# A change to a kernel

A Trainium2 kernel in raw Bass. Each change is traced through the code before it is run; then its result is given, and at the end why.

## The inputs

From the reference program:

~~~python
D_MODEL = 2048
BATCH = 1
SEQ = 128
DEPTH = 1
DEC_BATCH = 1
DEC_SEQ = 512
PAST_LEN = 128
GRID_W = 64
N_MOD = 6
EPS = 1e-6
DN_HEADS = 8
DN_DK = 128
DN_DV = 128
DN_CHUNK = 64
CONV_K = 3
QK_W = DN_HEADS * DN_DK
V_W = DN_HEADS * DN_DV
GM_GROUPS = 8
GM_CH = 128
GM_WIDTH = GM_GROUPS * GM_CH
GM_CHUNK = 128
N_IN = 2 * QK_W + 2 * V_W + 4 * DN_HEADS + 2 * GM_WIDTH + 2 * D_MODEL
PEER_HEADS = 8
PEER_NKEYS = 128
PEER_EXPERTS = PEER_NKEYS * PEER_NKEYS
PEER_DKEY = 256
PEER_TOPK = 16
PEER_TOKEN_BLOCK = 128
kernel_name = "hybrid_deltanet_gmlp_peer_diffusion_step"
_drawn_inputs = setup_inputs
def setup_inputs(seed: int = 0) -> dict:
    key = jax.random.key(seed)
    ks = jax.random.split(key, 32)
    f32 = jnp.float32
    L, D = DEPTH, D_MODEL
    nrm = lambda k, shape, scale: jax.random.normal(k, shape, f32) * scale
    dt = jnp.exp(jax.random.uniform(ks[11], (L, 2, DN_HEADS), f32, np.log(1e-3), np.log(1e-1)))
    return {
        'x_prompt': nrm(ks[0], (BATCH, SEQ, D), 1.0),
        'x_sample': nrm(ks[1], (DEC_BATCH, DEC_SEQ, D), 1.0),
        'state_delta': nrm(ks[2], (DEC_BATCH, DEPTH, 2, DN_HEADS, DN_DK, DN_DV), DN_DK ** -0.5),
        'c': nrm(ks[3], (DEC_BATCH, D), 1.0),
        'c_ctx': nrm(ks[4], (D,), 1.0),
        'w_mod': nrm(ks[5], (L, D, N_MOD * D), D ** -0.5),
        'b_mod': nrm(ks[6], (L, N_MOD * D), 0.02),
        'norm_mix': 1.0 + nrm(ks[7], (L, D), 0.02),
        'w_in': nrm(ks[8], (L, D, N_IN), D ** -0.5),
        'conv_w': nrm(ks[9], (L, CONV_K, 2 * QK_W + V_W), CONV_K ** -0.5),
        'dn_a_log': jnp.log(jax.random.uniform(ks[10], (L, 2, DN_HEADS), f32, 1.0, 16.0)),
        'dn_dt_bias': dt + jnp.log(-jnp.expm1(-dt)),
        'dn_norm': 1.0 + nrm(ks[12], (L, DN_DV), 0.02),
        'gm_norm': 1.0 + nrm(ks[13], (L, GM_WIDTH), 0.02),
        'gm_w_s': nrm(ks[14], (L, GM_GROUPS, GM_CHUNK, GM_CHUNK), GM_CHUNK ** -0.5),
        'gm_b_s': 1.0 + nrm(ks[15], (L, GM_GROUPS, GM_CHUNK), 0.02),
        'w_branch_a': nrm(ks[16], (L, V_W, D), V_W ** -0.5),
        'w_branch_b': nrm(ks[17], (L, GM_WIDTH, D), GM_WIDTH ** -0.5),
        'w_out': nrm(ks[18], (L, D, D), D ** -0.5),
        'norm_ffn': 1.0 + nrm(ks[19], (L, D), 0.02),
        'peer_w_query': nrm(ks[20], (L, D, PEER_HEADS, PEER_DKEY), D ** -0.5),
        'peer_sub_keys': nrm(ks[21], (L, PEER_HEADS, 2, PEER_NKEYS, PEER_DKEY // 2), (PEER_DKEY // 2) ** -0.5),
        'peer_u': nrm(ks[22], (L, PEER_EXPERTS, D), D ** -0.5),
        'peer_v': nrm(ks[23], (L, PEER_EXPERTS, D), PEER_HEADS ** -0.5),
        'norm_final': 1.0 + nrm(ks[24], (D,), 0.02),
    }
def setup_inputs(seed=0):
    import zlib
    import numpy as np
    out = dict(_drawn_inputs(seed))
    spreads = {}
    factors = {'dn_norm': 22.505,
     'gm_norm': 20.016,
     'gm_b_s': 22.832,
     'norm_ffn': 10.89,
     'norm_final': 8.146}
    for name, (base, spread) in spreads.items():
        noise = np.random.default_rng([zlib.crc32(name.encode()), seed]).standard_normal(out[name].shape)
        drawn = base * np.exp(spread * noise) if base else spread * noise
        out[name] = __import__('jax').numpy.asarray(drawn.astype(out[name].dtype))
    for name, factor in factors.items():
        out[name] = (out[name] * factor).astype(out[name].dtype)
    return out
~~~

## The kernel

This version passes the check below. Parts that the changes do not touch are left out, as marked.

~~~python
import math
from contextlib import ExitStack
import numpy as np
import concourse.bass as bass
from concourse import mybir
from concourse.alu_op_type import AluOpType as ALU
ACT = mybir.ActivationFunctionType
AX_X = mybir.AxisListType.X
F32 = mybir.dt.float32
I32 = mybir.dt.int32
U32 = mybir.dt.uint32
P = 128
D = 2048
# ... lines 14 to 16 left out
LAT = NT - P
H = 8
HD = H * P
NMOD = 6
TOPK = 16
NKEYS = 128
EPS = 1e-6
COL = 512
TILE = 2048
LEVELS = 7
BIG = 1e30
LOWEST = -3.0e38
FULL = 4
FEW = 4
# ... lines 31 to 35 left out
DENSE = 224
SPARE = 2 * P - DENSE
PARTS = P // SPARE
HALF = 64
TOKENS = 8
# ... lines 41 to 47 left out
        self.engine, self.sem, self.count = engine, sem, 0
# ... lines 49 to 56 left out
def after(e, sem, n):
    if n > 0:
        e.wait_ge(sem, n)
def wide(ap, n):
    return ap.unsqueeze(2).to_broadcast([P, ap.shape[1], n])
# ... lines 62 to 70 left out
    t.tri = sb("tri", [2, P])
# ... lines 72 to 80 left out
    t.beta = sb("beta", [NB, 2 * H])
    t.log_decay = sb("log_decay", [NB, 2 * H])
# ... lines 83 to 86 left out
    t.ps = ctx.enter_context(nc.psum_tensor("ps", [P, 8, COL], F32))
# ... lines 88 to 111 left out
    t.rows, t.issued, t.held = 0, 0, 0
    c, l, p, r = (Store() for _ in range(4))
    at = lambda o, n: t.m[:, o:o + n]
    blocks = lambda ap, nb: ap.rearrange("p (b n) -> p b n", b=nb)
    tiled = lambda o, nt: at(o, KD * nt).rearrange("p (k n) -> p k n", k=KD)
    for g, first, nb in ((c, 0, 1), (l, 1, 4), (p, 1, 1), (r, 2, 3)):
        g.cond, g.first, g.nb, g.nt, g.ctx = min(first, 1), first, nb, nb * P, first == 0
# ... lines 119 to 122 left out
        g.heads = at(C, 3 * H * g.nt).rearrange("p (w n) -> p w n", n=g.nt)
# ... lines 124 to 188 left out
        mm = pe.matmul(out, weights[:, k * P:(k + 1) * P], x[:, k, :], start=(k == 0), stop=(k == chunks - 1))
# ... lines 190 to 192 left out
        mm = pe.matmul(out[32 * j:32 * j + 32, :], t.scond[:, k + j, :], weights[:, j * COL:(j + 1) * COL],
                       start=start, stop=stop, tile_position=(0, 32 * j))
# ... lines 195 to 230 left out
def take(t, counts, slots, base=0, extra=()):
    t.ids = [*range(base, base + slots), *extra]
    out, t.slots, t.held = [], len(t.ids), t.rows
    for n in counts:
        n = min(n, ROWS - t.rows)
        out.append(range(t.rows, t.rows + n))
        t.rows += n
    for e in range(max(t.held, t.issued), t.rows):
        place_row(t, e, t.ids[(e - t.held) % t.slots])
    return out
# ... lines 241 to 258 left out
def gather_until(pool, nc, t, a, stop):
    for e in range(t.issued, stop):
        after(pool, t.rows_used, t.freed[e])
        slot, full, _ = t.place[e]
        gather_row(pool, nc, t, a, e, slot, full)
    t.issued = max(t.issued, stop)
# ... lines 265 to 290 left out
def use_rows(dve, nc, t, rows):
    for e in rows:
        slot, full, landed = t.place[e]
        dve.wait_ge(full, landed)
        if turns(t, e):
            weigh(dve, nc, t, e)
        use_row(dve, nc, t, e, slot)
# ... lines 298 to 303 left out
def modulation(nc, t, a):
# ... lines 305 to 315 left out
    copied, turned, row_ps, row_read, rows_in = (t.sem("mo_" + n) for n in (
        "copied", "turned", "row_ps", "row_read", "rows_in"))
    x_done, sumsq, rstd, xn_done, biased = (t.sem("mo_" + n) for n in ("x_done", "sumsq", "rstd", "xn_done", "biased"))
    ss, root, inv = t.stat[:, 48:53], t.stat[:, 53:58], t.stat[:, 58:63]
    with nc.Block() as block:
# ... lines 321 to 399 left out
        def _(dve):
# ... lines 401 to 411 left out
            for b in range(1, NB):
                for i in range(2):
                    dve.wait_ge(row_ps, 2 * b + i - 1)
                    cols = x[b][:, i * COL:(i + 1) * COL]
# ... lines 416 to 433 left out
def mixer_input(nc, t, a):
    c, l = t.group[:2]
    x = t.normed
    turned, lat_read, ctx_read = (t.sem("mi_" + n) for n in ("turned", "lat_read", "ctx_read"))
    with nc.Block() as block:
# ... lines 439 to 452 left out
        def _(pe):
            for k in range(KD):
# ... lines 455 to 459 left out
                mm.then_inc(turned, 1)
# ... lines 461 to 464 left out
def qkv(nc, t, a, g, block):
    nt, nb, ctx = g.nt, g.nb, g.ctx
    h, heads = g.h, g.heads
# ... lines 468 to 473 left out
    beta, log_decay, beg, gl = (x[:, blocks, :] for x in (t.beta, t.log_decay, t.beg, t.g))
# ... lines 475 to 479 left out
    behind = take(t, [0] * tiles if ctx else [2] + [4, 5] * 10 + [4, 2, 0], 6)
# ... lines 481 to 490 left out
    def _(pool):
        for n in range(tiles):
            if ctx:
                mod_feed(pool, t, a, n)
            else:
                if 1 <= n <= normed:
                    pool.wait_ge(norm_step, 2 * n)
                    nc.gpsimd.tensor_tensor(heads[:, n - 1, :], s[(n - 1) % 2], norm, ALU.mult).then_inc(qk_done, 1)
# ... lines 499 to 502 left out
        nc.gpsimd.tensor_copy(t.gate_rows[:], gl[:, 0, 0:H].unsqueeze(2).to_broadcast([P, H, P])).then_inc(first_staged, 1)
# ... lines 504 to 556 left out
    def _(dve):
# ... lines 558 to 575 left out
        def last_product():
            dve.wait_ge(gates, 9)
            nc.vector.tensor_tensor(beg, beg, beta, ALU.mult).then_inc(gates, 1)
# ... lines 579 to 609 left out
    def _(act):
# ... lines 611 to 620 left out
        for n in range(tiles):
# ... lines 622 to 632 left out
            else:
                nc.scalar.activation(heads[:, n, :], y[n % 2], ACT.Silu).then_inc(silu_done, 1)
            gelu_rows(act, nc, t, behind[n])
            if n == q + 6 and not ctx:
                act.wait_ge(gates, 8)
                nc.scalar.activation(beg, log_decay, ACT.Exp).then_inc(gates, 1)
# ... lines 639 to 641 left out
            if n == q + 2:
                act.wait_ge(gates, 2)
                nc.scalar.activation(beta, raw[:, :, 0:16], ACT.Sigmoid)
                nc.scalar.activation(log_decay, beg, ACT.Abs).then_inc(gates, 1)
                act.wait_ge(gates, 3)
                nc.scalar.activation(log_decay, log_decay, ACT.Exp, scale=-1.0).then_inc(gates, 1)
                act.wait_ge(gates, 4)
                nc.scalar.activation(log_decay, log_decay, ACT.Ln, bias=1.0).then_inc(gates, 1)
        if ctx:
            mod_copy(act, nc, t, tiles // 4 - 1)
        if ctx:
            act.wait_ge(gates, 8)
            nc.scalar.activation(beg, log_decay, ACT.Exp).then_inc(gates, 1)
    t.tiles += tiles
def deltanet(nc, t, a, g, block):
    nb, ctx, heads, o_all = g.nb, g.ctx, g.heads, g.o_all
    r8 = t.m[:, RING:RING + 8192].rearrange("p (u h n) -> p u h n", u=8, h=H)
    pm, m_, mt, lev, kbe, wt = (r8[:, i] for i in (0, 1, 2, slice(3, 5), 5, 6))
    e8 = t.m[:, E:E + 4096].rearrange("p (u h n) -> p u h n", u=4, h=H)
    more = t.m[:, g.more:g.more + 5 * HD].rearrange("p (u h n) -> p u h n", u=5, h=H)
    kd, vn = e8[:, 0], e8[:, 1]
    qd, qk = [e8[:, 2], e8[:, 3]], [r8[:, 7], more[:, 0]]
    x_, xt = [more[:, 1], more[:, 2]], [more[:, 3], more[:, 4]]
    gb = t.gate_rows[:]
    nmask = g.d(4096, 1792).rearrange("p (r l n) -> p r l n", r=2, l=LEVELS)
    above = g.d(5888, 256).rearrange("p (r n) -> p r n", r=2)
    below = g.d(6144, 256).rearrange("p (r n) -> p r n", r=2)
    st, st2 = (g.d(o, HD).rearrange("p (h n) -> p h n", h=H) for o in (6400, 7424))
    tail = t.stat[:, 0:8]
# ... lines 671 to 677 stand in the diff
        return t.ps[:, i:i + 2, :].rearrange("p u (h n) -> p (u h) n", h=4)
    def half(ap, u):
        return ap[:, 4 * u:4 * u + 4]
    def changed(ap, k, second):
        return ap.rearrange("p h (a t n) -> p h a t n", t=2, n=2 ** k)[:, :, :, second, :]
# ... lines 683 to 692 stand in the diff
    order = [(r, j, j if r == 0 else nb - 1 - j) for r in range(2) for j in range(nb)]
    def tokens(ap, b):
        return ap[:, :, b * P:(b + 1) * P]
    @block.sync
    def _(sp):
        if not ctx:
            sp.dma_start(t.h_rows, h_part).then_inc(h_out, 16)
        if ctx:
            sp.wait_ge(s["batch_done"], 1)
            sp.dma_start(a["new_state"][0].rearrange("h d e -> d h e"), st).then_inc(s["state_out"], 16)
        for r in range(2):
            if not ctx:
                after(sp, s["batch_done"], nb * r)
                sp.dma_start(st, a["state"][r].rearrange("h d e -> d h e")).then_inc(s["state_in"], 16)
# ... lines 707 to 713 stand in the diff
        load_tile(sp, t, a["w_z"], 2, 2)
        sp.wait_ge(s["vn_ps"], 4 * nb)
        load_tile(sp, t, a["w_z"], 3, 3)
        sp.wait_ge(s["s_ps"], 4 * nb)
        if ctx:
            sp.wait_ge(s["batch_done"], 2)
            sp.dma_start(a["new_state"][1].rearrange("h d e -> d h e"), st).then_inc(s["state_out"], 16)
            sp.wait_ge(s["state_out"], 32)
    @block.gpsimd
    def _(pool):
        def masked(n, r, k):
            if k > 2:
                pool.wait_ge(s["p_ps"], 12 * n + 2 * (k - 2))
            else:
                after(pool, s["p_ps"], 12 * (n - 1) + 2 * (k + 4))
            nc.gpsimd.tensor_tensor(lev[:, k % 2], mt, over(nmask[:, 1 - r, k], H),
                                    ALU.mult).then_inc(s["level_masked"], 1)
        def first_levels(n, r, j, b):
# ... lines 732 to 738 stand in the diff
                after(pool, s["state_out"], 16 * r)
                nc.gpsimd.memset(st, 0.0).then_inc(s["zeroed"], 1)
                pool.wait_ge(s["zeroed"], n + 1)
# ... lines 742 to 774 stand in the diff
            for h in range(H):
                mm = pe.matmul(bank(out + h // 4)[:, h % 4], lhs[:, h], rhs(h), start=True, stop=True)
            return mm
        def turned(out, ap):
            for h in range(H):
                mm = pe.transpose(bank(out + h // 4)[:, h % 4], ap[:, h], t.ident[:])
            return mm
        def half_products(out, u, lhs, rhs):
            for h in range(4 * u, 4 * u + 4):
                mm = pe.matmul(bank(out + u)[:, h % 4], lhs[:, h], rhs[:, h], start=True, stop=True)
            return mm
        def paired_products(out, u, lhs, rhs):
            for h in range(4 * u, 4 * u + 4):
                for j in range(2):
                    side = slice(64 * j, 64 * j + 64)
                    mm = pe.matmul(bank(out + u)[side, h % 4, side], lhs[:, h, side], rhs[:, h, side],
                                   start=True, stop=True, tile_position=(0, 64 * j))
            return mm
        def changed_products(side, u, lhs, rhs, k, second):
            pairs = P // 2 ** (k + 1)
            for h in range(4 * u, 4 * u + 4):
                for j in range(2):
                    rows = slice(64 * j, 64 * j + 64)
                    a = slice(pairs // 2 * j, pairs // 2 * (j + 1)) if 1 < k < LEVELS - 1 else slice(0, pairs)
                    mm = pe.matmul(compact(bank(2 + u), k, side)[rows, h % 4, a], lhs[:, h, rows],
                                   changed(rhs, k, second)[:, h, a], start=True, stop=True,
# ... lines 801 to 810 stand in the diff
            pe.wait_ge(s["diff_done"], 5 * n + 5)
            products(0, ks, lambda h: q[:, h]).then_inc(s["kq_ps"], 1)
# ... lines 813 to 832 stand in the diff
            if ctx:
                pe.wait_ge(s["zeroed"], n + 1)
            else:
                pe.wait_ge(s["state_in"], 16 * (r + 1))
            for u in range(2):
                pe.wait_ge(s["w_copied"], 2 * n + u + 1)
                for h in range(4 * u, 4 * u + 4):
                    pe.matmul(bank(2 + u)[:, h % 4], xt[n % 2][:, h], vn[:, h], start=True, stop=False)
                    mm = pe.matmul(bank(2 + u)[:, h % 4], wt[:, h], st[:, h], start=False, stop=True)
                mm.then_inc(s["vn_ps"], 1)
            pe.wait_ge(s["qd_done"], n + 1)
            if n + 1 < 2 * nb:
                pe.wait_ge(s["mt_copied"], 2 * n + 4)
            for u in range(2):
                pe.wait_ge(s["vn_copied"], 2 * n + u + 1)
                for h in range(4 * u, 4 * u + 4):
                    pe.matmul(bank(4 + u)[:, h % 4], qd[n % 2][:, h], st[:, h], start=True, stop=False)
                    mm = pe.matmul(bank(4 + u)[:, h % 4], qk[n % 2][:, h], vn[:, h], start=False, stop=True)
# ... lines 851 to 890 stand in the diff
                dve.wait_ge(s["exp_done"], 5 * n + 2 * u + 1)
                for h in range(4 * u, 4 * u + 4):
                    ins = nc.vector.scalar_tensor_tensor(
                        out=m_[:, h], in0=bank(6 + h // 4)[:, h % 4], scalar=gate(t.beta, r, b, h, 1),
                        in1=m_[:, h], op0=ALU.mult, op1=ALU.mult)
                ins.then_inc(s["m_done"], 1)
        def begin(n, r, j, b):
            x, y = x_[n % 2], xt[n % 2]
            dve.wait_ge(s["m_done"], 2 * n + 2)
            step.sig(nc.vector.tensor_tensor(x, m_, over(nmask[:, r, 0], H), ALU.mult))
            dve.wait_ge(s["exp_done"], 5 * n + 5)
            dve.wait_ge(s["kq_ps"], n + 1)
            nc.vector.tensor_tensor(qk[n % 2], banks(0), qk[n % 2], ALU.mult).then_inc(s["tok_done"], 1)
            step.sync()
            nc.vector.tensor_tensor(x, x, over(t.ident[:], H), ALU.add)
            dve.wait_ge(s["mt_copied"], 2 * n + 2)
            step.sig(nc.vector.tensor_tensor(y, mt, over(nmask[:, 1 - r, 0], H), ALU.mult))
# ... lines 908 to 958 stand in the diff
    @block.scalar
    def _(act):
# ... lines 961 to 980 stand in the diff
                for u in range(2):
                    act.wait_ge(s["p_ps"], 12 * n + 2 * (k - 1) + u + 1)
                    nc.scalar.activation(half(pm, u), bank(4 + u), ACT.Copy).then_inc(s["p_copied"], 1)
# ... lines 984 to 991 stand in the diff
            if n + 1 < 2 * nb:
                transposed(n + 1)
            for u in range(2):
                act.wait_ge(s["vn_ps"], 2 * n + u + 1)
                nc.scalar.activation(half(vn, u), bank(2 + u), ACT.Copy).then_inc(s["vn_copied"], 1)
def branches(nc, t, a, g, block):
    nt, nb, ctx, h, o = g.nt, g.nb, g.ctx, g.h, g.o_all
# ... lines 999 to 1001 left out
    staged = [g.d(4096 + (2 + i) * nt, nt).rearrange("p (b n) -> p b n", b=nb) for i in range(2)]
# ... lines 1003 to 1014 left out
    behind = take(t, [0] * (2 * H + 1) if ctx else [5, 4] * (H // 2) + [34] + [5] * (H - 2) + [4, 0], 4)
# ... lines 1016 to 1032 left out
    def _(pool):
        pool.wait_ge(t.batch_done, 2 * nb)
# ... lines 1035 to 1111 left out
    def _(dve):
        dve.wait_ge(t.batch_done, 2 * nb)
# ... lines 1114 to 1200 left out
    nt, nb, ctx, h, merged = g.nt, g.nb, g.ctx, g.h, g.merged
# ... lines 1202 to 1205 left out
    behind = take(t, [0] * KD if ctx else [2] * 5 + [1] * 9 + [0, 0] if nb == 1 else [10] * (KD - 3) + [8, 0, 0], 5)
# ... lines 1207 to 1295 left out
def merge_one(nc, t, a, g, block):
    ctx, h, merged = g.ctx, g.h, g.merged
    sig = [t.m[:, E + i * COL:E + (i + 1) * COL] for i in range(2)]
    row_part, other = t.m[:, E + 2 * COL:E + 3 * COL], t.m[:, E + 3 * COL:E + 4 * COL]
    behind = take(t, [0] * 16 if ctx else [2] * 5 + [1] * 9 + [0, 0], 5)
    m0 = 5 * H
    gate_done, part_done, sum_done, turned, merged_done, ahead = (t.sem("mo_" + n) for n in (
# ... lines 1303 to 1328 left out
    def _(pe):
        def turn(c):
# ... lines 1331 to 1334 left out
            mm.then_inc(turned, 1)
# ... lines 1336 to 1362 left out
    def _(act):
        def keep(c):
            act.wait_ge(turned, c + 1)
# ... lines 1366 to 1389 left out
    def _(dve):
        if not ctx:
            dve.wait_ge(t.mix_read, H)
        for c in range(4):
            for u, dst in ((0, row_part), (1, other)):
# ... lines 1395 to 1398 left out
                else:
                    after(dve, turned, c)
                nc.vector.tensor_tensor(dst, t.ps[:, 2 * u + 1, :], sig[u], ALU.mult).then_inc(part_done, 1)
                if not u:
                    use_rows(dve, nc, t, behind[4 * c])
                    use_rows(dve, nc, t, behind[4 * c + 1])
            dve.wait_ge(part_done, 2 * c + 2)
            nc.vector.tensor_tensor(row_part, row_part, other, ALU.add).then_inc(sum_done, 1)
            use_rows(dve, nc, t, behind[4 * c + 2])
            use_rows(dve, nc, t, behind[4 * c + 3])
# ... lines 1409 to 1413 left out
def output_projection(nc, t, a, g, block):
    nb, ctx, merged, x = g.nb, g.ctx, g.merged, g.x
    last = nb == 3
    part = g.part.rearrange("p (b n) -> p b n", b=nb)
    x2_in, gt_in, norm_in, bank_done, part_done, part_added, sq_done, scaled = (t.sem("op%d_%s" % (nb, n)) for n in (
# ... lines 1419 to 1425 stand in the diff
        fin_in, fin_step, fin_root, y_out = (t.sem("cf_" + n) for n in ("in", "step", "root", "y_out"))
        t.context_done, t.context_out = fin_step, y_out
    rstd, step, h2_done, ahead = (t.sem("ei%d_%s" % (nb, n)) for n in ("rstd", "scaled", "h2_done", "ahead"))
    ss4, one = ss, t.stat[:, 32:32 + nb]
    rows_in = [t.m[:, C + 10240:C + 10240 + D] if last and b == 0 else g.h2[:, b] for b in range(nb)]
# ... lines 1431 to 1434 left out
    def scaled_input(dve, b):
# ... lines 1436 to 1444 left out
        for k in range(3):
            cols = slice(k * COL, (k + 1) * COL)
            nc.vector.scalar_tensor_tensor(out=h2[:, cols], in0=h2[:, cols], scalar=ss1, in1=g.shift2[:, cols],
                                           op0=ALU.mult, op1=ALU.add).then_inc(h2_done, 1)
        cols = slice(3 * COL, D)
        nc.vector.scalar_tensor_tensor(out=h2[:, cols], in0=x[:, b, cols], scalar=ss1, in1=g.scale2[:, cols],
                                       op0=ALU.mult, op1=ALU.mult).then_inc(step, 1)
        dve.wait_ge(step, 2 * b + 2)
        nc.vector.tensor_tensor(h2[:, cols], h2[:, cols], g.shift2[:, cols], ALU.add).then_inc(h2_done, 1)
    def scaled_ahead(dve):
        dve.wait_ge(part_added, 3 * nb)
        for b in range(nb):
            for k in range(3):
                cols = slice(k * COL, (k + 1) * COL)
# ... lines 1459 to 1538 left out
    def _(dve):
# ... lines 1540 to 1557 left out
        for c in range(4):
            for b in range(nb):
# ... lines 1560 to 1566 left out
                if c == 3:
                    dve.wait_ge(part_done, 3 * nb + b + 1)
                    cols = x[:, b, c * COL:D]
                    nc.vector.tensor_tensor(cols, cols, part[:, b], ALU.add).then_inc(part_added, 1)
                use_rows(dve, nc, t, behind[nb * c + b + 1])
                if last and c == 3 and b:
                    scaled_input(dve, b - 1)
            if last and c == 1:
# ... lines 1575 to 1582 left out
    def _(pool):
        if last:
            gather_rows(pool, nc, t, a, behind, 0)
            pool.wait_ge(x2_in, 16 * nb)
        elif ctx:
            pool.wait_ge(t.ahead, t.loaded)
        for c in range(4):
            for b in range(nb):
                pool.wait_ge(part_done, nb * c + b + 1)
# ... lines 1592 to 1600 stand in the diff
    nb, x, h2t, rows_in, h2_done = g.nb, g.x, g.h2t, t.rows_in, t.h2_done
    turned, copied = (t.sem("ei%d_%s" % (nb, n)) for n in ("turned", "copied"))
    t.h2_copied = copied
    @block.scalar
    def _(act):
        t.root(act, nb - 1)
        for b in range(nb):
            act.dma_start(t.x_rows[g.first + b], x[:, b]).then_inc(t.x_spilled, 16)
        for b in range(nb):
            for k in range(4):
                act.wait_ge(turned, 4 * b + k + 1)
# ... lines 1612 to 1618 left out
    def _(pe):
        for b in range(nb):
            for k in range(KD):
# ... lines 1622 to 1627 left out
                if k % 4 == 3:
                    mm.then_inc(turned, 1)
def scores(nc, t, a, g, block):
    nb, nt, ctx, h2t = g.nb, g.nt, g.ctx, g.h2t
# ... lines 1632 to 1635 left out
    heads = lambda ap: ap.rearrange("p (b h k) -> p b h k", b=nb, h=H)
# ... lines 1637 to 1651 left out
    keys_in, query_done, score_ps, score_read, step_done, exp_done = (t.sem("sc%d_%s" % (nb, n)) for n in (
# ... lines 1653 to 1665 left out
    behind = take(t, [12, 3, 3, 2, 3, 3, 3, 2, 0] if nb == 3 else [0 if ctx else 4] + [0] * H, 4 if nb == 3 else 3)
# ... lines 1667 to 1679 left out
    def _(pool):
        def distances(pool, h):
            pool.wait_ge(spot_done, h + 1)
            nc.gpsimd.tensor_tensor(spot_at, spot_f, apart.to_broadcast([P, 2 * n5]), ALU.mult).then_inc(spread_step, 1)
            for u in range(2):
                nc.gpsimd.tensor_tensor(
                    key_at[:, u * n5:(u + 1) * n5].rearrange("p (b k) -> p b k", b=nb), keyf[h % 2][u],
                    steps.unsqueeze(1).to_broadcast([P, nb, TOPK]), ALU.add).then_inc(spread_step, 1)
            pool.wait_ge(spread_step, 5 * h + 5)
            after(pool, keys_done, h - 1)
            for u in range(2):
                cut = lambda ap: ap[:, u * n5:(u + 1) * n5].rearrange("p (b k) -> p b k", b=nb)
                nc.gpsimd.tensor_tensor(
                    far[h % 2][:, u * nb * 256:(u + 1) * nb * 256].rearrange("p (b k j) -> p b k j", b=nb, k=TOPK),
                    cut(key_at).unsqueeze(2).to_broadcast([P, nb, TOPK, TOPK]),
                    cut(spot_at).unsqueeze(3).to_broadcast([P, nb, TOPK, TOPK]), ALU.subtract).then_inc(spread_step, 1)
# ... lines 1696 to 1702 left out
        else:
            if spread:
# ... lines 1705 to 1707 left out
                nc.gpsimd.tensor_tensor(steps, t.iota, apart.to_broadcast([P, TOPK]), ALU.mult).then_inc(spread_step, 1)
# ... lines 1709 to 1743 left out
    def soften(act):
        act.wait_ge(exp_done, 1)
        nc.scalar.activation(g.best, g.best, ACT.Exp).then_inc(exp_done, 1)
# ... lines 1747 to 1767 left out
    def _(dve):
        step = Chain(dve, step_done)
        def top(n):
# ... lines 1771 to 1773 left out
            for b in range(nb):
                ins = nc.vector.max(value[u][:, b, 0:8], part(b))
# ... lines 1776 to 1778 left out
            for b in range(nb):
                ins = nc.vector.match_replace(out=rest[:, b], in_to_replace=value[u][:, b, 0:8],
                                              in_values=part(b), imm_value=LOWEST)
            ins.then_inc(score_read, 1)
            dve.wait_ge(score_read, n + 1)
            for b in range(nb):
                ins = nc.vector.max(value[u][:, b, 8:16], rest[:, b])
            step.step(ins)
            for b in range(nb):
                ins = nc.vector.max_index(where[:, b, 8:16], value[u][:, b, 8:16], rest[:, b])
            step.step(ins)
            step.step(nc.vector.tensor_copy(keyf[n // 2 % 2][u], where))
        def route(h):
            for lo, hi, w, o in ((0, FULL, TOPK, 0), (FULL, TOPK, FEW, FULL * TOPK)):
                n = hi - lo
                ins = nc.vector.tensor_tensor(
# ... lines 1795 to 1800 left out
            for b in range(nb):
                ins = nc.vector.max(best[:, b, 0:8], sums[:, b])
# ... lines 1803 to 1805 left out
            for b in range(nb):
                ins = nc.vector.match_replace(out=left[:, b], in_to_replace=best[:, b, 0:8], in_values=sums[:, b],
                                              imm_value=LOWEST)
            step.step(ins)
            for b in range(nb):
                ins = nc.vector.max(best[:, b, 8:16], left[:, b])
            step.step(ins)
            for b in range(nb):
                ins = nc.vector.max_index(spot[:, b, 8:16], best[:, b, 8:16], left[:, b])
# ... lines 1815 to 1822 left out
            first, second = spot_f[:, 0:n5], spot_f[:, n5:2 * n5]
            step.step(nc.vector.scalar_tensor_tensor(out=first, in0=by4, scalar=float(FULL - FULL * TOPK // FEW),
                                                     in1=by16, op0=ALU.add, op1=ALU.max))
            for out, w in ((down[0], TOPK), (down[1], FEW)):
                ins = nc.vector.scalar_tensor_tensor(out=out, in0=first, scalar=-float(w), in1=at, op0=ALU.mult,
                                                     op1=ALU.add)
            step.step(ins)
            ins = nc.vector.scalar_tensor_tensor(out=second, in0=down[1], scalar=float(FULL * FEW - FULL * TOPK),
# ... lines 1831 to 1838 left out
            ins = nc.vector.tensor_tensor(spots.rearrange("p (m j) -> p m j", j=TOPK),
# ... lines 1840 to 1842 left out
            for u in range(2):
                four = spots[:, u * nb * 256:(u + 1) * nb * 256].rearrange("p (b k j) -> p b k j", b=nb, k=TOPK)
                ins = nc.vector.tensor_tensor(
                    four, four, keyf[h % 2][u].unsqueeze(2).to_broadcast([P, nb, TOPK, TOPK]), ALU.mult)
            step.step(ins)
            for u in range(2):
                ins = nc.vector.tensor_reduce(
# ... lines 1850 to 1853 left out
        def nearest(h):
            dve.wait_ge(near_done, h + 1)
            for u in range(2):
                ins = nc.vector.tensor_reduce(
# ... lines 1858 to 1888 left out
def experts(nc, t, a, block):
    r = t.group[3]
    lead, spare, last = t.segments[1:]
# ... lines 1892 to 1895 left out
     aux_in, consts_in, fin_step, fin_root, y_done, folded, turned, joined, squared, norm_step, dense_out) = (
# ... lines 1897 to 1919 left out
    slot_of, fill, before, last_in, fills = [], [], [], [None] * 4, [0] * 4
# ... lines 1921 to 1947 left out
    behind = take(t, counts, 4)
# ... lines 1949 to 1952 left out
        return sum(TOKENS for at in starts[h] if at < s)
# ... lines 1954 to 1974 left out
        for k, rows in enumerate(behind):
# ... lines 1976 to 2225 left out
        def gate(h, s):
            g = group_at[h].get(s - 1)
            if g is not None:
                bank = t.ps[:, 2 + g % 2, :].rearrange("p (u i) -> p i u", u=TOKENS)
                cols = acts[:, :, TOKENS * g:TOKENS * (g + 1)]
                dve.wait_ge(gate_ps, GROUPS * h + g + 1)
                dve.wait_ge(act_done, HALF * h + s)
                nc.vector.tensor_tensor(cols[:, 0:s], bank[:, 0:s], cols[:, 0:s], ALU.mult)
                nc.vector.tensor_copy(cols[:, s:HALF], bank[:, s:HALF]).then_inc(gated, 1)
            n = settled(h, s)
            if n:
                dve.wait_ge(act_done, HALF * h + s + 1)
                dve.wait_ge(gated, gated_by[HALF * h + s] - 1)
                nc.vector.tensor_tensor(acts[:, s, 0:n], acts[:, s, 0:n], fresh[s % 2][:, 0:n],
                                        ALU.mult).then_inc(gated, 1)
# ... lines 2241 to 2366 left out
    tri = np.stack([i[:, None] <= i[None, :], i[:, None] >= i[None, :]], 1).astype(np.float32)
    lower = []
    for level in range(LEVELS):
        b = 2 ** level
        half = (i // b) % 2
        lower.append(-((i[:, None] // (2 * b) == i[None, :] // (2 * b)) & (half[:, None] == 1) & (half[None, :] == 0)).astype(np.float32))
    masks = np.stack([np.stack(lower), np.stack([m.T for m in lower])])
    strict = i[:, None] > i[None, :]
    above = np.stack([np.where(strict, 0, BIG), np.where(strict.T, 0, BIG)])
    below = np.stack([np.where(strict.T | (ident > 0), 0, -BIG), np.where(strict | (ident > 0), 0, -BIG)])
# ... lines 2377 to 2379 left out
    tokens = np.arange(LAT)
# ... lines 2381 to 2385 left out
    rows, cols = enc(tokens // 64).astype(np.float32), enc(tokens % 64).astype(np.float32)
# ... lines 2387 to 2392 left out
    at = np.cumsum([0, 3 * HD, HD, 4 * H, HD, HD, D, D])
# ... lines 2394 to 2436 left out
~~~

## The check

Each version is built for the chip and then run in the instruction-level simulator with its race detector on. The run must end, and the outputs must be finite and agree with the reference within bounds. A version can fail by a data race, a semaphore race, a deadlock, NaN or inf, wrong values, a read of memory that it has not written, or a refusal by the build. The simulator fills memory that was never written with NaN and refuses most reads of bytes that still belong to an earlier tile.

## Change 1, to the kernel above

~~~diff
--- before.py
+++ after.py
@@ -671,7 +671,7 @@
     h_part = t.m[:, HL + D:HL + 4 * D]
     h_out, h_in = t.sem("dn_h_out"), t.sem("dn_h_in")
     loads = 0 if ctx else 2 * nb - 1
-    behind = take(t, [4] * loads, 3, 6)
+    behind = take(t, [2] + [3] * (loads - 1) if loads else [], 3, 6)
     def bank(i):
         return t.ps[:, i, :].rearrange("p (h n) -> p h n", h=4)
     def banks(i):
@@ -683,10 +683,10 @@
     def compact(ap, k, side):
         return ap[:, :, side * 64:side * 64 + 64].rearrange("p h (a n) -> p h a n", n=2 ** k)
     s = {n: t.sem("dn_" + n) for n in (
-        "decay_ps", "gram_ps", "kq_ps", "ktok_ps", "vtok_ps", "mt_ps", "p_ps", "q_ps", "w_ps", "vn_ps",
+        "decay_ps", "gram_ps", "kq_ps", "ktok_ps", "vtok_ps", "mt_ps", "p_ps", "left_ps", "right_ps", "w_ps", "vn_ps",
         "o_ps", "s_ps",
         "staged", "zeroed", "state_scaled", "qd_done", "level_masked",
-        "diff_done", "m_done", "tok_done", "tok_read", "x_done", "x_step", "batch_done",
+        "diff_done", "m_done", "tok_done", "vtok_read", "ktok_read", "x_done", "xt_done", "x_step", "o_read", "batch_done",
         "er_done", "exp_done", "mt_copied", "p_copied", "w_copied", "vn_copied",
         "state_out", "state_in")}
     t.h_in, t.batch_done = h_in, s["batch_done"]
@@ -707,7 +707,7 @@
         if not ctx:
             sp.wait_ge(t.rows_used, behind[-1].stop)
             sp.dma_start(h_part, t.h_rows).then_inc(h_in, 16)
-        sp.wait_ge(s["q_ps"], 24 * nb)
+        sp.wait_ge(s["right_ps"], 24 * nb)
         load_tile(sp, t, a["w_z"], 0, 0)
         load_tile(sp, t, a["w_z"], 1, 1)
         sp.wait_ge(s["w_ps"], 4 * nb)
@@ -732,7 +732,7 @@
             pool.wait_ge(s["mt_copied"], 2 * n + 2)
             masked(n, r, 1)
             masked(n, r, 2)
-        def state(n, r, j, b):
+        def scale_state(n, r, j, b):
             last = P - 1 if r == 0 else 0
             after(pool, s["batch_done"], n)
             if ctx:
@@ -742,33 +742,34 @@
             elif j == 0:
                 pool.wait_ge(s["state_in"], 16 * (r + 1))
             pool.wait_ge(s["er_done"], n + 1)
-            q = qd[n % 2]
-            nc.gpsimd.tensor_tensor(st2, st, q[:, :, last:last + 1].to_broadcast([P, H, P]),
+            nc.gpsimd.tensor_tensor(st2, st, qd[n % 2][:, :, last:last + 1].to_broadcast([P, H, P]),
                                     ALU.mult).then_inc(s["state_scaled"], 1)
+        def scale_queries(n, r, j, b):
             pool.wait_ge(s["state_scaled"], n + 1)
-            nc.gpsimd.tensor_tensor(q, q, tokens(heads[:, 0:8], b), ALU.mult).then_inc(s["qd_done"], 1)
+            nc.gpsimd.tensor_tensor(qd[n % 2], qd[n % 2], tokens(heads[:, 0:8], b), ALU.mult).then_inc(s["qd_done"], 1)
         def stage(n, r, j, b):
             after(pool, s["decay_ps"], n)
             gl = t.g[:, g.first + b, 8 * r:8 * r + 8]
             nc.gpsimd.tensor_copy(gb, gl.unsqueeze(2).to_broadcast([P, H, P])).then_inc(s["staged"], 1)
         first_levels(0, *order[0])
         for n, at in enumerate(order):
-            state(n, *at)
+            r = at[0]
+            scale_state(n, *at)
+            masked(n, r, 3)
             if n + 1 < 2 * nb:
                 stage(n + 1, *order[n + 1])
-            for k in range(3, LEVELS):
-                masked(n, at[0], k)
-                if n == 0 and k == 3 and not ctx:
-                    pool.wait_ge(h_out, 16)
-                    gather_until(pool, nc, t, a, behind[0].start + 3)
-                if n < loads and (k == 3 and n or k == 4 and not n or k == 6):
-                    gather_until(pool, nc, t, a, min(behind[n].start + (5 if k == 6 else 4), t.rows))
+            for k in range(4, LEVELS):
+                masked(n, r, k)
+            scale_queries(n, *at)
+            if n == 0 and loads:
+                pool.wait_ge(h_out, 16)
+                gather_until(pool, nc, t, a, behind[0].start + 3)
+            elif n + 1 < loads:
+                gather_until(pool, nc, t, a, behind[n + 1].start + 2)
             if n + 1 < 2 * nb:
                 first_levels(n + 1, *order[n + 1])
-            if n < loads:
-                gather_until(pool, nc, t, a, min(behind[n].start + 6, t.rows))
-            if n < loads:
-                gather_until(pool, nc, t, a, min(behind[n].start + 7, t.rows))
+            if n + 1 < loads:
+                gather_until(pool, nc, t, a, behind[n + 1].stop)
     @block.tensor
     def _(pe):
         def products(out, lhs, rhs):
@@ -801,10 +802,12 @@
                                    tile_position=(0, 64 * j))
             return mm
         def decays(n, r, j, b):
+            after(pe, s["staged"], n)
+            after(pe, s["vtok_read"], n)
+            products(0, gb, lambda h: t.tri[:, r, :]).then_inc(s["decay_ps"], 1)
+        def gram(n, r, j, b):
             ks = tokens(heads[:, 8:16], b)
-            after(pe, s["staged"], n)
-            after(pe, s["tok_read"], n)
-            products(0, gb, lambda h: t.tri[:, r, :]).then_inc(s["decay_ps"], 1)
+            after(pe, s["ktok_read"], n)
             products(6, ks, lambda h: ks[:, h]).then_inc(s["gram_ps"], 1)
         def scores_of(n, r, j, b):
             q, ks = tokens(heads[:, 0:8], b), tokens(heads[:, 8:16], b)
@@ -813,20 +816,47 @@
         def turn_m(n, r, j, b):
             pe.wait_ge(s["m_done"], 2 * n + 2)
             turned(6, m_).then_inc(s["mt_ps"], 1)
-        def level(n, r, k):
+        def sub_products(n, k, u):
             pe.wait_ge(s["level_masked"], 6 * n + k)
+            pe.wait_ge(s["x_done"], 11 * n + 1 + (2 * (k - 2) + u + 1 if k > 1 else 0))
+            if k == 1:
+                after(pe, s["o_read"], 2 * (n - 1) + u + 1)
+            products_of = paired_products if 1 < k < LEVELS - 1 else half_products
+            products_of(4, u, lev[:, k % 2], x_[n % 2]).then_inc(s["p_ps"], 1)
+        def left_products(n, r, k, u):
+            pe.wait_ge(s["p_copied"], 12 * n + 2 * (k - 1) + u + 1)
+            after(pe, s["xt_done"], 12 * n + 2 * (k - 2) + u + 1 if k > 1 else 0)
+            changed_products(1, u, xt[n % 2], pm, k, r).then_inc(s["left_ps"], 1)
+        def right_products(n, r, k, u):
+            pe.wait_ge(s["p_copied"], 12 * n + 2 * (k - 1) + u + 1)
+            after(pe, s["xt_done"], 12 * n + 2 * (k - 2) + u + 1 if k > 1 else 0)
+            changed_products(0, u, pm, xt[n % 2], k, 1 - r).then_inc(s["right_ps"], 1)
+        def levels(n, r, j, b):
             for u in range(2):
-                pe.wait_ge(s["x_done"], 13 * n + 1 + (2 * (k - 2) + u + 1 if k > 1 else 0))
-                products_of = paired_products if 1 < k < LEVELS - 1 else half_products
-                products_of(4, u, lev[:, k % 2], x_[n % 2]).then_inc(s["p_ps"], 1)
+                sub_products(n, 1, u)
+            pe.wait_ge(s["tok_done"], n + 1)
+            turned(0, tokens(heads[:, 16:24], b)).then_inc(s["vtok_ps"], 1)
+            after(pe, s["batch_done"], n)
+            pe.wait_ge(s["mt_copied"], 2 * n + 2)
+            turned(6, tokens(heads[:, 8:16], b)).then_inc(s["ktok_ps"], 1)
+            for k in range(1, LEVELS):
+                if k < LEVELS - 1:
+                    for u in range(2):
+                        left_products(n, r, k, u)
+                for u in range(2):
+                    right_products(n, r, k, u)
+                    if k < LEVELS - 1:
+                        sub_products(n, k + 1, u)
+                if n + 1 < 2 * nb:
+                    if k == 3:
+                        decays(n + 1, *order[n + 1])
+                    if k == 4:
+                        gram(n + 1, *order[n + 1])
+        def finish(n, r, j, b):
+            if n + 1 < 2 * nb:
+                scores_of(n + 1, *order[n + 1])
             for u in range(2):
-                pe.wait_ge(s["p_copied"], 12 * n + 2 * (k - 1) + u + 1)
-                if k < LEVELS - 1:
-                    changed_products(1, u, xt[n % 2], pm, k, r)
-                changed_products(0, u, pm, xt[n % 2], k, 1 - r).then_inc(s["q_ps"], 1)
-        def finish(n, r, j, b):
-            for u in range(2):
-                pe.wait_ge(s["x_done"], 13 * n + 12 + u)
+                pe.wait_ge(s["xt_done"], 12 * n + 10 + u + 1)
                 half_products(4, u, kbe, xt[n % 2]).then_inc(s["w_ps"], 1)
             if n + 1 < 2 * nb:
                 turn_m(n + 1, *order[n + 1])
@@ -851,40 +881,29 @@
                 mm.then_inc(s["o_ps"], 1)
                 half_products(6, u, kd, vn).then_inc(s["s_ps"], 1)
         decays(0, *order[0])
+        gram(0, *order[0])
         scores_of(0, *order[0])
         turn_m(0, *order[0])
         for n, at in enumerate(order):
-            r, j, b = at
-            pe.wait_ge(s["tok_done"], n + 1)
-            turned(0, tokens(heads[:, 16:24], b)).then_inc(s["vtok_ps"], 1)
-            after(pe, s["batch_done"], n)
-            pe.wait_ge(s["mt_copied"], 2 * n + 2)
-            turned(6, tokens(heads[:, 8:16], b)).then_inc(s["ktok_ps"], 1)
-            for k in range(1, LEVELS):
-                level(n, r, k)
-                if n + 1 < 2 * nb:
-                    if k == 4:
-                        decays(n + 1, *order[n + 1])
-                    if k == 5:
-                        scores_of(n + 1, *order[n + 1])
+            levels(n, *at)
             finish(n, *at)
     @block.vector
     def _(dve):
         step = Chain(dve, s["x_step"])
         def gate(ap, r, b, u, w):
             return ap[:, g.first + b, 8 * r + u:8 * r + u + w]
-        def differences(n, r, j, b):
-            last = P - 1 if r == 0 else 0
+        def differences(n, u, r, j, b):
             dve.wait_ge(s["er_done"], n + 1)
-            for u in range(2):
-                for out, mask, op in ((m_, above, ALU.max), (qk[n % 2], below, ALU.min)):
-                    for h in range(4 * u, 4 * u + 4):
-                        ins = nc.vector.scalar_tensor_tensor(
-                            out=out[:, h], in0=bank(h // 4)[:, h % 4], scalar=gate(t.log_decay, r, b, h, 1),
-                            in1=mask[:, r, :], op0=ALU.subtract, op1=op)
-                    ins.then_inc(s["diff_done"], 1)
-            nc.vector.tensor_tensor(tail, banks(0)[:, :, last], gate(t.log_decay, r, b, 0, 8),
-                                    ALU.subtract).then_inc(s["diff_done"], 1)
+            for out, mask, op in ((m_, above, ALU.max), (qk[n % 2], below, ALU.min)):
+                for h in range(4 * u, 4 * u + 4):
+                    ins = nc.vector.scalar_tensor_tensor(
+                        out=out[:, h], in0=bank(h // 4)[:, h % 4], scalar=gate(t.log_decay, r, b, h, 1),
+                        in1=mask[:, r, :], op0=ALU.subtract, op1=op)
+                ins.then_inc(s["diff_done"], 1)
+            if u:
+                last = P - 1 if r == 0 else 0
+                nc.vector.tensor_tensor(tail, banks(0)[:, :, last], gate(t.log_decay, r, b, 0, 8),
+                                        ALU.subtract).then_inc(s["diff_done"], 1)
         def strict(n, r, j, b):
             dve.wait_ge(s["gram_ps"], n + 1)
             for u in range(2):
@@ -908,51 +927,56 @@
             step.sync()
             nc.vector.tensor_tensor(y, y, over(t.ident[:], H), ALU.add).then_inc(s["x_done"], 1)
         def level(n, r, k):
+            if k < LEVELS - 1:
+                for u in range(2):
+                    dve.wait_ge(s["left_ps"], 10 * n + 2 * (k - 1) + u + 1)
+                    dve.wait_ge(s["x_done"], 11 * n + 1 + 2 * (k - 1))
+                    cols = changed(half(x_[n % 2], u), k, r)
+                    nc.vector.tensor_tensor(cols, cols, compact(bank(2 + u), k, 1), ALU.add).then_inc(s["x_done"], 1)
             for u in range(2):
-                dve.wait_ge(s["q_ps"], 12 * n + 2 * (k - 1) + u + 1)
-                dve.wait_ge(s["x_done"], 13 * n + 1 + 2 * (k - 1))
-                if k < LEVELS - 1:
-                    cols = changed(half(x_[n % 2], u), k, r)
-                    nc.vector.tensor_tensor(cols, cols, compact(bank(2 + u), k, 1), ALU.add)
+                dve.wait_ge(s["right_ps"], 12 * n + 2 * (k - 1) + u + 1)
+                after(dve, s["xt_done"], 12 * n + 2 * (k - 1))
                 cols = changed(half(xt[n % 2], u), k, 1 - r)
-                nc.vector.tensor_tensor(cols, cols, compact(bank(2 + u), k, 0), ALU.add).then_inc(s["x_done"], 1)
-        differences(0, *order[0])
+                nc.vector.tensor_tensor(cols, cols, compact(bank(2 + u), k, 0), ALU.add).then_inc(s["xt_done"], 1)
+        for u in range(2):
+            differences(0, u, *order[0])
         strict(0, *order[0])
         begin(0, *order[0])
         for n, at in enumerate(order):
             r, j, b = at
-            if 0 < n < loads:
-                use_rows(dve, nc, t, behind[n][0:1])
+            rows = behind[n] if n < loads else range(0)
+            if n:
+                use_rows(dve, nc, t, rows[:-2])
             for k in range(1, LEVELS):
                 level(n, r, k)
-                if n < loads and (k == 4 or k == 3 and n == 0):
-                    use_rows(dve, nc, t, behind[n][k - 3:k - 2])
                 if k == 1:
+                    dve.wait_ge(s["vtok_ps"], n + 1)
+                    nc.vector.tensor_tensor(vn, banks(0), wide(gate(t.beta, r, b, 0, 8), P),
+                                            ALU.mult).then_inc(s["vtok_read"], 1)
+                elif k == 2:
                     dve.wait_ge(s["ktok_ps"], n + 1)
                     nc.vector.tensor_tensor(kbe, banks(6), wide(gate(t.beg, r, b, 0, 8), P), ALU.mult)
-                elif k == 2:
-                    nc.vector.tensor_tensor(kd, banks(6), wide(tail, P), ALU.mult)
                 elif k == 3:
-                    dve.wait_ge(s["vtok_ps"], n + 1)
-                    nc.vector.tensor_tensor(vn, banks(0), wide(gate(t.beta, r, b, 0, 8), P),
-                                            ALU.mult).then_inc(s["tok_read"], 1)
-                elif n + 1 < 2 * nb and k == 4:
-                    differences(n + 1, *order[n + 1])
-                elif n + 1 < 2 * nb and k == 5:
-                    strict(n + 1, *order[n + 1])
-                if n < loads and k == 5:
-                    use_rows(dve, nc, t, behind[n][2:3])
+                    nc.vector.tensor_tensor(kd, banks(6), wide(tail, P), ALU.mult).then_inc(s["ktok_read"], 1)
+                    if n:
+                        use_rows(dve, nc, t, rows[-2:-1])
+                elif n + 1 < 2 * nb:
+                    if k == 6:
+                        strict(n + 1, *order[n + 1])
+                    else:
+                        differences(n + 1, k - 4, *order[n + 1])
+            if n == 0:
+                use_rows(dve, nc, t, rows[-2:-1])
             if n + 1 < 2 * nb:
                 begin(n + 1, *order[n + 1])
+            use_rows(dve, nc, t, rows[-1:])
             for u in range(2):
                 out = half(o_all[:, b], u)
                 dve.wait_ge(s["o_ps"], 2 * n + u + 1)
                 if r == 0:
-                    nc.vector.tensor_copy(out, bank(4 + u))
+                    nc.vector.tensor_copy(out, bank(4 + u)).then_inc(s["o_read"], 1)
                 else:
-                    nc.vector.tensor_tensor(out, out, bank(4 + u), ALU.add)
-                if n < loads and u == 0:
-                    use_rows(dve, nc, t, behind[n][3:4])
+                    nc.vector.tensor_tensor(out, out, bank(4 + u), ALU.add).then_inc(s["o_read"], 1)
             dve.wait_ge(s["state_scaled"], n + 1)
             dve.wait_ge(s["s_ps"], 2 * n + 2)
             nc.vector.tensor_tensor(st, st2, banks(6), ALU.add).then_inc(s["batch_done"], 1)
@@ -961,20 +985,21 @@
         def root(n):
             act.wait_ge(s["decay_ps"], n + 1)
             nc.scalar.activation(qd[n % 2], banks(0), ACT.Exp).then_inc(s["er_done"], 1)
-        def exponents(n):
-            for u in range(2):
-                for i, (ap, scale) in enumerate(((m_, -1.0), (qk[n % 2], 1.0))):
-                    act.wait_ge(s["diff_done"], 5 * n + 2 * u + i + 1)
-                    nc.scalar.activation(half(ap, u), half(ap, u), ACT.Exp, scale=scale).then_inc(s["exp_done"], 1)
-            act.wait_ge(s["diff_done"], 5 * n + 5)
-            nc.scalar.activation(tail, tail, ACT.Exp).then_inc(s["exp_done"], 1)
+        def exponents(n, u):
+            for i, (ap, scale) in enumerate(((m_, -1.0), (qk[n % 2], 1.0))):
+                act.wait_ge(s["diff_done"], 5 * n + 2 * u + i + 1)
+                nc.scalar.activation(half(ap, u), half(ap, u), ACT.Exp, scale=scale).then_inc(s["exp_done"], 1)
+            if u:
+                act.wait_ge(s["diff_done"], 5 * n + 5)
+                nc.scalar.activation(tail, tail, ACT.Exp).then_inc(s["exp_done"], 1)
         def transposed(n):
             act.wait_ge(s["mt_ps"], n + 1)
             after(act, s["level_masked"], 6 * n)
             for u in range(2):
                 nc.scalar.activation(half(mt, u), bank(6 + u), ACT.Copy).then_inc(s["mt_copied"], 1)
         root(0)
-        exponents(0)
+        for u in range(2):
+            exponents(0, u)
         transposed(0)
         for n in range(2 * nb):
             for k in range(1, LEVELS):
@@ -984,8 +1009,8 @@
                 if n + 1 < 2 * nb:
                     if k == 4:
                         root(n + 1)
-                    if k == 5:
-                        exponents(n + 1)
+                    if k >= 5:
+                        exponents(n + 1, k - 5)
             for u in range(2):
                 act.wait_ge(s["w_ps"], 2 * n + u + 1)
                 nc.scalar.activation(half(wt, u), bank(4 + u), ACT.Copy, scale=-1.0).then_inc(s["w_copied"], 1)
@@ -1419,7 +1444,7 @@
         "x_in", "gt_in", "norm_in", "bank_done", "part_done", "part_added", "sq_done", "scaled"))
     t.sq_done = sq_done
     ss = t.stat[:, 0:4 * nb].rearrange("p (b c) -> p b c", c=4)
-    behind = take(t, [12, 4, 4, 4, 4, 4, 3, 2, 0, 0, 0, 0, 0] if last else [0] * (4 * nb + 1), 4)
+    behind = take(t, [12, 4, 4, 4, 4, 4, 3, 2, 0, 0, 0, 0, 0] if last else [0] * 5 if ctx else [0, 2, 2, 2, 2], 4)
     if last:
         x_c, gt_c, norm_c = (t.m[:, o:o + D] for o in (C + 8192, C + 10240, HL + 6144))
         total, ss_c = t.group[0].h2[:, 0], t.stat[:, 60:61]
@@ -1592,9 +1617,9 @@
                 if c < 3:
                     cols = x[:, b, c * COL:(c + 1) * COL]
                     nc.gpsimd.tensor_tensor(cols, cols, part[:, b], ALU.add).then_inc(part_added, 1)
-                if last:
+                if not ctx:
                     gather_rows(pool, nc, t, a, behind, nb * c + b + 1)
-        if last:
+        if not ctx:
             gather_ahead(pool, nc, t, a)
     t.tiles += KD
 def expert_input(nc, t, a, g, block):
~~~

### Trace

1. Diff in order.
- Row plan: `take(t, [4] * loads, 3, 6)` becomes `[2] + [3] * (loads - 1)`.
- Semaphores: `q_ps` splits into `left_ps`/`right_ps`, `tok_read` into `vtok_read`/`ktok_read`; `xt_done` and `o_read` are new.
- SP: the `w_z` loads wait for `right_ps` 24·nb.
- Pool: `state` splits into `scale_state` and `scale_queries`; gathers move.
- PE: `gram` (banks 6, 7) leaves `decays` (0, 1); `level` becomes `sub_products` (4+u), `left_products` and `right_products` (2+u).
- DVE: `differences` goes by half; `level` does both left adds, then both right adds; token products and row uses move.
- ACT: `exponents` goes by half at k = 5, 6.
- Output projection: row counts for nb = 1, and its gather condition.

2. Counts. Per block n, `x_done` gets 1 from `begin` plus 2 for each of k = 1..5, so 11. `xt_done` gets 2·6 = 12, `left_ps` 10, `right_ps` 12. For n = 0, k = 2, u = 0, `sub_products` waits `x_done` 11·0+1+1 = 2, the first left add. For n = 1, k = 2 it waits 13 = 11+1+1. k = 6, u = 1 waits 11n+1+10 = 11n+11, the last. `finish` waits `xt_done` 12n+11 and 12n+12. SP's 24·nb equals 12·2nb. All agree.

3. Can PE read an unfinished `xt` at k = 1, where `after(..., 0)` does not wait? `sub_products(n, 1, u)` has already waited `x_done` 11n+1, posted by the `y` add in `begin`. For k = 2, u = 0 the wait is 12n+1, the k = 1 right add of that half. Closed by those waits.

4. Is `pm` overwritten under `right_products`? ACT writes half u of level k+1 after `p_ps` 12n+2k+u+1, from `sub_products(n, k+1, u)`. PE issues that after `right_products(n, r, k, u)`, and the Trainium skill's TensorE page states that MATMULs start and complete in program order. Half 0 may be rewritten during right u = 1, which reads heads 4..7 only. Separate bytes.

5. Bank 4+u: level k+1 overwrites what ACT copied at level k. PE's `right_products(k, u)` waited `p_copied` 12n+2(k-1)+u+1 first. At k = 1 the earlier user is the output sum of n-1, read by DVE; `after(pe, s["o_read"], 2 * (n - 1) + u + 1)` gives 1 and 2 for n = 1. The old cover, `batch_done`, now follows the k = 1 products, but `o_read` replaces it.

6. Bank 2+u within one level. PE order at k = 1: left u0 (bank 2, columns 64..127 of each head), left u1 (bank 3), right u0 (bank 2, columns 0..63), sub(2, 0), right u1 (bank 3), sub(2, 1). Left u0 posts `left_ps` = 1. DVE then passes `dve.wait_ge(s["left_ps"], 10 * n + 2 * (k - 1) + u + 1)` and reads `compact(bank(2 + u), k, 1)`, bank 2, on all 128 partitions.
Does anything hold right u0 until that read ends? It waits `p_copied` 12n+1, already met for left u0, and no `xt_done` at k = 1. At k = 2 its `xt_done` wait is 12n+1, again what left already passed. Neither is posted by the left add. That add posts `x_done`, which `right_products` does not wait for; sub(k+1, u), which does, comes after right(k, u).

7. Do disjoint columns close it? `compact` makes the bytes disjoint: 64..127 read, 0..63 written. The products write rows 0..63 and 64..127, so all four quadrants of bank 2, and DVE reads all four. The Trainium skill's PSUM page says a TensorE write and a VectorE read of one bank and quadrant collide even at disjoint columns, without arbitration, and that the guard must be by bank and quadrant.
In the old code `q_ps` was posted only after both sides of half u were written, so DVE read an idle bank. The split removed that. The pair recurs at k = 1..5, u = 0, 1, for every n. PE has only left u1 between the increment and the write, so an overlap is likely and no order exists.

8. Between levels: left(k, u) waits `xt_done` 12n+2(k-2)+u+1, after DVE's last read of bank 2+u at level k-1. Right at k = 6 has the same guard. `finish` writes 2+u after `xt_done` 12n+12. Left at k = 1 of the next block follows `vn_copied`, which PE waited in `finish`. Only the within-level pair is open.

9. Banks 0, 1: `decays(n+1)` waits `vtok_read` n+1, posted at DVE k = 1. ACT's `root` reads, then DVE's `differences` waits `er_done`. `scores_of(n+1)` waits `diff_done` 5(n+1)+5, the `tail` read. Vtok waits `tok_done`. Banks 6, 7: `gram(n+1)` waits `ktok_read` n+1, posted by `kd`; `turn_m` waits `m_done`; the state product waits `mt_copied` 2n+4. Each use has its wait.

10. Is there a cycle through n+1? PE decays at k = 3, ACT root at k = 4, DVE half 0 after level 4, ACT exponents after the k = 5 copies, DVE half 1 after level 5, ACT half 1 after k = 6, DVE strict after level 6, then scores and `turn_m` in `finish`. Each link needs only earlier work. `exp_done` values: m at 5n+1 and 5n+3, `tail` at 5n+5, as `strict` and `begin` expect.

11. Pool: `scale_state(n)` posts `state_scaled`; `scale_queries` follows masked level 6 and waits for it. PE's `qd_done` n+1 is needed only in `finish`, after the levels. `masked(n, r, 3)` waits `p_ps` 12n+2, free since PE issues level 1 first. `stage(n+1)` waits `decay_ps` n+1, and PE needs `staged` n+1 at the end of k = 3. No cycle.

12. Rows, nb = 4: loads = 7, total 2+18 = 20, three slots. After block 0 Pool gathers start+3, then to `behind[1].stop`, rows 3 and 4, which reuse the slots of rows 0 and 1; DVE uses row 0 after level 6 and row 1 after `begin(1)`, neither needing that gather. Block n ≥ 1 uses its first row before level 1, the second at k = 3, the third after `begin`. Pool's target start+2 of the next block needs the second freed, the stop target the third. No cycle. The 8 rows moved away appear as `[0, 2, 2, 2, 2]`; the buffers of those slots are in lines left out, so they are not judged.

13. Weighing. Steps 2 to 5 and 8 to 12 close on printed lines. Step 6 leaves a VectorE read and TensorE writes of bank 2+u unordered from the first level of the first block. The bytes do not overlap, so values and progress look sound; a check by bytes alone would let it through. By bank it is a conflict on every schedule. The forecast is a race on that bank, with some doubt about how finely it is judged.

Verdict before the run: it fails with a data race (chance of passing: 33 in 100).

### Result

The version failed with a data race.

~~~text
PsumBankConflict: PSUM bank conflict (core 0): DVE READ(ps) and the earlier PE WRITE(ps) both use PSUM bank 2, partitions 0-31, and nothing orders them: the earlier instruction is PE instruction #846 and engine DVE is only synchronized with PE instructions through #833.
Prior Instruction I-2085 :  PE Matmult out=[dt.float32@ps_set+1280:[[4096, 64], [1, 64]]] in=[dt.float32@arena_sb_set+26882:[[50176, 128], [4, 32], [1, 2]], dt.float32@arena_sb_set+256:[[50176, 128], [1, 64]]] start_tensor_calc=True stop_tensor_calc=True tile_size=(128, 64) tile_position=(0, 0) 
Current Instruction I-2906 : DVE TensorTensor wait:S[dn_x_done]>=1 out=[dt.float32@arena_sb_set+24576:[[50176, 128], [4, 128], [1, 2]]] in=[dt.float32@arena_sb_set+24576:[[50176, 128], [4, 128], [1, 2]], dt.float32@ps_set+1088:[[4096, 128], [128, 4], [1, 64]]] op=AluOpType.add  update:S[dn_x_done]++1
~~~

## Trying a fix

Step 6 found it: DVE I-2906, the left add behind dn_x_done>=1, reads bank 2 at 1088, ordered only through PE #833. PE #846, I-2085, is a right u0 product at 1280. `right_products` must wait for that half's left add at k = 1..5.

~~~diff
--- before.py
+++ after.py
@@ -829,4 +829,6 @@
             changed_products(1, u, xt[n % 2], pm, k, r).then_inc(s["left_ps"], 1)
         def right_products(n, r, k, u):
+            if k < LEVELS - 1:
+                pe.wait_ge(s["x_done"], 11 * n + 2 * k + u)
             pe.wait_ge(s["p_copied"], 12 * n + 2 * (k - 1) + u + 1)
             after(pe, s["xt_done"], 12 * n + 2 * (k - 2) + u + 1 if k > 1 else 0)
~~~

The left add of half u at level k raises `x_done` to 11n+2k+u, so bank 2+u is idle when the right products write it. The count equals the wait of `sub_products` at k+1. DVE issues both left adds before waiting for `right_ps`, so no cycle appears. At k = 6 there is no left add and no wait. The remaining risk is a hidden fault in the moved rows, whose output projection buffers lie in left-out lines. Chance of passing: 84 in 100.

The patched version passed the check.

The run passes, so the new wait leaves no bank conflict for the check to report; the patched version was not run on a chip. The patch cures the fault and keeps the split. It gives up the overlap of the right products of half u with that half's left add, at k = 1..5. The wait in `sub_products` for k > 1 now repeats it. The risk that the forecast saw in the moved rows did not show.

## Why change 1 failed

The rule that decides is the Trainium skill's PSUM page: no unordered access by two engines to one bank and quadrant, whatever the columns. Before the change `q_ps` followed both sides of a half, so DVE read a bank that PE had finished with.

A chip would be harmed where the accesses overlap: the same page measures collisions even at disjoint columns, with wrong reads.

The trace in hindsight. Step 6 decided it, naming right u = 0 against the left add in bank 2 at the first level, and step 7 supplied the bank-and-quadrant rule. Recounted and holding: 11 `x_done`, 12 `xt_done`, 10 `left_ps` and 12 `right_ps` per block; the wait of 13 at n = 1, k = 2; 20 rows in step 12. The recurrence at u = 1 also holds, since `sub_products(n, k + 1, 0)` waits only for the left add of half 0. Step 7's sentence that PE has only left u1 between the increment and the write is true of half 0 alone: for half 1, right u = 0 and `sub_products(n, k + 1, 0)` with its wait stand between.

The doubt in step 13, how finely the conflict is judged, is settled: the simulator reports it by bank and partitions, though the columns differ. Step 12 left the moved rows' slots unjudged because their lines are not printed, so step 13 says too much where it has step 12 close on printed lines; the patched version keeps those rows as the change placed them, and it passed.

To carry over. When one semaphore that followed several matmul writes to a PSUM bank is split so the reader may start after the first part, check that every later write to that bank and quadrant waits for the read; disjoint columns do not separate them.
